# A change to a kernel

A Trainium2 kernel in Tile. Each change is traced through the code before it is run; then its result is given, and at the end why.

## The inputs

From the reference program:

~~~python
D_MODEL = 1024
BATCH = 1
SEQ = 256
DEPTH = 1
MEM_LEN = 256
DA_HEADS = 8
DA_DK = D_MODEL // (2 * DA_HEADS)
DA_DV = 2 * DA_DK
Q_BLOCK = 128
RET_HEADS = 4
RET_DV = D_MODEL // RET_HEADS
RET_DK = RET_DV // 2
RET_CHUNK = 128
MEM_HEADS = 4
MEM_DH = D_MODEL // MEM_HEADS
N_BRANCH = 3
BRANCH_W = D_MODEL
N_GROUPS = 4
EXPERTS_PER_GROUP = 4
N_EXPERTS = N_GROUPS * EXPERTS_PER_GROUP
EXPERT_TOPK = 2
D_FF_EXPERT = D_MODEL // 2
DEEPNORM_ALPHA = (2.0 * DEPTH) ** 0.25
DEEPNORM_BETA = (8.0 * DEPTH) ** -0.25
EPS = 1e-5
SPLIT_SIZES = (DA_HEADS * 2 * DA_DK, DA_HEADS * 2 * DA_DK, DA_HEADS * DA_DV,
               RET_HEADS * RET_DK, RET_HEADS * RET_DK, RET_HEADS * RET_DV, RET_HEADS * RET_DV,
               MEM_HEADS * MEM_DH, N_BRANCH * D_MODEL)
SPLIT_POINTS = tuple(int(v) for v in np.cumsum(SPLIT_SIZES)[:-1])
IN_WIDTH = int(sum(SPLIT_SIZES))
VALUE_SLOTS = (2, 5)
kernel_name = 'hybrid_diffattn_retention_memxattn_hmoe_deepnorm'
~~~

The reference program's inputs, by name, type and shape:

~~~text
x: float32 [1, 256, 1024]
mem: float32 [1, 256, 1024]
w_in: float32 [1, 1024, 10240]
b_gate: float32 [1, 3072]
w_mem_kv: float32 [1, 1024, 2048]
da_lambda: float32 [1, 4, 64]
da_norm_g: float32 [1, 128]
ret_gn_g: float32 [1, 1024]
ret_gn_b: float32 [1, 1024]
w_branch: float32 [1, 3, 1024, 1024]
w_o: float32 [1, 1024, 1024]
ln1_g: float32 [1, 1024]
ln1_b: float32 [1, 1024]
w_rg: float32 [1, 1024, 4]
b_rg: float32 [1, 4]
w_re: float32 [1, 1024, 16]
b_re: float32 [1, 16]
w1: float32 [1, 16, 1024, 512]
w3: float32 [1, 16, 1024, 512]
w2: float32 [1, 16, 512, 1024]
ln2_g: float32 [1, 1024]
ln2_b: float32 [1, 1024]
~~~

## The kernel

This version passes the check below. Parts that the changes do not touch are left out, as marked.

~~~python
import math
from contextlib import ExitStack
import concourse.bass as bass
import concourse.tile as tile
from concourse import mybir
from concourse._compat import with_exitstack
from concourse.masks import make_identity
F32 = mybir.dt.float32
F32R = mybir.dt.float32r
BF16 = mybir.dt.bfloat16
I32 = mybir.dt.int32
AF = mybir.ActivationFunctionType
OP = mybir.AluOpType
AX = mybir.AxisListType
PSUM = bass.MemoryType.PSUM
T, D = 256, 1024
KC = D // 128
NT = T // 128
ALPHA = 2.0 ** 0.25
EPS = 1e-5
LAM0 = 0.2
DA_H, RET_H, MEM_H = 8, 4, 4
NE = 16
FF = 512
SLOTS = 64
BIG = 1e30
RAW_BUFS = 8
HL_BUFS = 4
MEM_AT = (0, 1, 1, 2, 3, 5, 6, 7)
DA_AT = (0, 1, 2, 3, 5, 6, 7, 8, 10)
RET_AT = (0, 1, 2, 4)
AHEAD = (6,) * 16
SEL = 8
RW = (3, 4, 5)
G0 = (0, 1, 2, 3, 4, 5, 6, 7)
LO = 1
POOL = (0, 1, 4, 6)
GATHER = (10, 13, 17, 21, 25, 28, 32, 34)
BACK = (37, 40, 45, 50)
BACK0 = (48, 50, 52, 56)
TURN = 2
TURN1 = 4
PROD1 = 5
PROD = 3
SCAT = 3
ROWS = (4, 4, 19, 22)
SPREAD = (6, 9, 18, 21)
FINE = 16
HOT = (0, 10)
WARM = (8, 8, 28)
FALLBACK = True
class Weights:
    def __init__(self, nc, pools, halves, plain=(), pieces={}):
        self.nc = nc
        self.raw_p, self.hl_p, self.region = pools
# ... lines 56 to 60 left out
        self.raw, self.hl, self.where = {}, {}, {}
# ... lines 62 to 67 left out
    def load(self, where=None, parts=1):
        if self.loaded == len(self.halves) or (where is not None and where not in self.lent):
            return
        i = self.loaded
        parts = self.pieces.get(i, parts)
        if where is None:
            t = self.raw_p.tile([128, 4, 512], F32, name="raw")
        else:
            t = self.region(where, [128, 4, 512], name="lraw")
        for v, src in self.halves[i]:
            d = v(t)
            n = src.shape[1]
            s = max(1, n // parts)
            for k in range(0, n, s):
                self.nc.sync.dma_start(d[:, k:k + s], src[:, k:k + s])
        self.raw[i], self.where[i] = t, where
        self.loaded += 1
    def lend(self, where):
        self.lent.add(where)
        self.load(where)
    def take_back(self, where):
        self.lent.discard(where)
    def free(self, i):
        del self.raw[i]
        self.load(self.where[i])
    def view(self, j):
        return self.raw[j // 2][:, 2 * (j % 2):2 * (j % 2) + 2, :]
    def copy(self, limit):
        while self.copied < min(self.n, self.done + self.reach) and len(self.hl) < limit and self.copied // 2 in self.raw:
            j = self.copied
            self.copied += 1
            if j // 2 in self.plain:
                continue
            hi = self.hl_p.tile([128, 2, 512], F32R, name="hi")
            lo = self.hl_p.tile([128, 2, 512], F32R, name="lo")
            self.nc.scalar.copy(hi, self.view(j))
            self.hl[j] = (hi, lo)
    def rest(self, count):
        while self.ready < self.copied and count > 0:
            j = self.ready
            self.ready += 1
            if j // 2 in self.plain:
                continue
            count -= 1
            hi, lo = self.hl[j]
            eng = self.nc.gpsimd if j in self.pool else self.nc.vector
            eng.tensor_sub(lo, self.view(j), hi)
            if j % 2 == 1:
                self.free(j // 2)
    def fill(self, limit):
        self.rest(self.n)
        while True:
            c = self.copied
            self.copy(min(limit, len(self.hl) + 1))
            self.rest(self.n)
            if self.copied == c:
                return
    def parts(self, j):
        return (self.view(j),) if j // 2 in self.plain else self.hl[j]
    def used(self, j):
        self.done = j + 1
        if j // 2 in self.plain:
            if j % 2 == 1:
                self.free(j // 2)
        else:
            del self.hl[j]
def half_views(w):
    v = w.rearrange("(k p) n -> p k n", p=128)
    n = v.shape[1]
    return [[(lambda t: t, v[:, i:i + 4, :])] for i in range(0, n, 4)]
def down_halves(w2):
    v = w2.rearrange("(k p) n -> p k n", p=128)
    return [[(lambda t: t.rearrange("p (k m) n -> p k (m n)", m=2), v[:, i:i + 2, :])] for i in range(0, 4, 2)]
@with_exitstack
def tile_block(
# ... lines 143 to 151 left out
    w_branch: bass.AP,
    w_o: bass.AP,
    ln: bass.AP,
    w_r: bass.AP,
    b_r: bass.AP,
    w1: bass.AP,
    w3: bass.AP,
    w2: bass.AP,
    out: bass.AP,
):
    nc = tc.nc
    ctx.enter_context(tc.manual_schedule())
    consts = ctx.enter_context(tc.tile_pool(name="consts", bufs=1))
    reg = ctx.enter_context(tc.tile_pool(name="reg", bufs=1))
    raw_p = ctx.enter_context(tc.tile_pool(name="rawp", bufs=RAW_BUFS))
    hl_p = ctx.enter_context(tc.tile_pool(name="hlp", bufs=HL_BUFS))
    work = ctx.enter_context(tc.tile_pool(name="work", bufs=2))
    tags = {"mp": ("wA", 2), "row1": ("wA", 2), "row3": ("wB", 2), "sig": ("wB", 2), "mpT": ("wB", 2), "daT": ("wC", 2),
            "dao": ("wC", 2), "daa": ("wD", 2)}
    def temp(shape, name, dt=F32):
        tag, bufs = tags[name]
        return work.tile(shape, dt, name=name, tag=tag, bufs=bufs)
    small = ctx.enter_context(tc.tile_pool(name="small", bufs=2))
    psum = ctx.enter_context(tc.tile_pool(name="psum", bufs=4, space=PSUM))
    def region(i, shape, dt=F32, name="r"):
        return reg.tile(shape, dt, name=f"{name}_{i}", tag=f"R{i}")
    def bank(tag, shape, bufs=4):
        t = psum.tile([128, 512], F32, name=tag, tag=tag, bufs=bufs)
        if shape is None:
            return t
        a, b = shape
        return t.rearrange("p (a b) -> p a b", a=a)
# ... lines 184 to 187 left out
    def block(w, c0):
        return half_views(w[:, c0:c0 + 512])
    def add(kind, g, src, c0):
        names.append((kind, g))
        halves.extend(block(src, c0))
# ... lines 193 to 226 left out
    W = Weights(nc, (raw_p, hl_p, region), halves, plain, {len(halves) - i: 2 for i in range(1, FINE)})
    cols_t = consts.tile([128, 24 + 8 + 8 + 1 + 16], F32, name="cols_t")
    mraw = raw_p.tile([128, KC, T], F32, name="raw")
# ... lines 230 to 235 left out
    xraw = raw_p.tile([128, KC, T], F32, name="raw")
# ... lines 237 to 241 left out
    nc.scalar.dma_start(lam_t, bass.AP(tensor=da_lambda.tensor, offset=da_lambda.offset, ap=[[0, 128], [1, 256]]))
    def split_to(hi, lo, src, step):
        n = src.shape[1]
        for k in range(0, n, step):
            nc.scalar.copy(hi[:, k:k + step], src[:, k:k + step])
            nc.vector.tensor_sub(lo[:, k:k + step], src[:, k:k + step], hi[:, k:k + step])
    junk = consts.tile([128, 128], F32, name="junk")
# ... lines 249 to 265 left out
    ident = consts.tile([128, 128], F32, name="ident")
    make_identity(nc, ident)
    dist = reg.tile([128, 384], F32, name="dist", tag="dist")
# ... lines 269 to 276 left out
    decay = reg.tile([128, RET_H, 256], F32, name="decay", tag="sel")
    for h in range(RET_H):
        nc.scalar.activation(decay[:, h, :], rel, AF.Exp, scale=math.log(1.0 - 2.0 ** (-5.0 - h)))
    before = consts.tile([128, 128], BF16, name="before")
# ... lines 281 to 283 left out
    ones = consts.tile([128, 128], BF16, name="ones")
    nc.gpsimd.memset(ones, 1.0)
    lower = consts.tile([128, 4, 4], F32, name="lower")
# ... lines 287 to 289 left out
    mhalf = consts.tile([128, 2], F32, name="mhalf")
    nc.gpsimd.memset(mhalf, -0.5)
    slot1 = consts.tile([128, SLOTS], F32, name="slot1")
    nc.gpsimd.iota(slot1, pattern=[[1, SLOTS]], base=1, channel_multiplier=0, allow_small_or_imprecise_dtypes=True)
    lprod = temp([128, 2, 64], "daT")
    nc.vector.tensor_mul(lprod, lam_t[:, 0:4:2, :], lam_t[:, 1:4:2, :])
    lsum = small.tile([128, 2], F32, name="lsum", bufs=1)
    nc.vector.reduce_sum(lsum, lprod, axis=AX.X)
    lexp = small.tile([128, 2], F32, name="lexp", bufs=1)
    nc.scalar.activation(lexp, lsum, AF.Exp)
    neglam = consts.tile([128, 1], F32, name="neglam")
    nc.vector.tensor_sub(neglam, lexp[:, 1:2], lexp[:, 0:1])
    nc.vector.tensor_scalar(neglam, neglam, -LAM0, None, op0=OP.add)
    mm = {}
    def stationary(j, first, hi, lo, ah, al, k0):
        if first:
            mm[j // 4] = [bank("mm", (2, 256)) for _ in range(2)]
        for kk in range(2):
            k = k0 + kk
            for c in range(4):
                p = mm[j // 4][c // 2][:, c % 2, :]
                cs = slice(c * 128, c * 128 + 128)
                for i, (w, a) in enumerate(((hi, ah), (hi, al), (lo, ah))):
                    nc.tensor.matmul(p, w[:, kk, cs], a[:, k, :], start=(k == 0 and i == 0 and c % 2 == 0),
                                     stop=(k == KC - 1 and i == 2), skip_group_check=True)
    def moving(j, first, hi, lo, ah, al, k0):
        if first:
            mm[j // 4] = [bank("mm", None) for _ in range(2)]
        for kk in range(2):
            k = k0 + kk
            for t in range(NT):
                p = mm[j // 4][t]
                ts = slice(t * 128, t * 128 + 128)
                for i, (w, a) in enumerate(((hi, ah), (lo, ah), (hi, al))):
                    nc.tensor.matmul(p, a[:, k, ts], w[:, kk, :], start=(k == 0 and i == 0),
                                     stop=(k == KC - 1 and i == 2))
    R = {}
    R["mk"] = region(4, [128, KC, T], name="mk")
    R["mq"] = region(6, [128, KC, T], name="mq")
    R["mv"] = region(5, [128, NT, D], name="mv")
    def copy_out(dst, src, scale, eng):
        if eng == 0:
            nc.scalar.activation(dst, src, AF.Copy, scale=scale)
        elif scale == 1.0:
            nc.vector.tensor_copy(dst, src)
        else:
            nc.vector.tensor_scalar(dst, src, scale, None, op0=OP.mult)
    def evac_T(key, g, banks, scale):
        for i, p in enumerate(banks):
            c = 4 * g + 2 * i
            copy_out(R[key][:, c:c + 2, :], p, scale, i)
    def evac_rows(key, g, banks):
        for t, p in enumerate(banks):
            copy_out(R[key][:, t, 512 * g:512 * g + 512], p, 1.0, t)
# ... lines 344 to 352 left out
        elif kind in ("mv", "dv", "rv"):
# ... lines 354 to 383 left out
    def at(slot, f, *a):
        side.setdefault(slot, []).append((f, a))
    def rsqrt_eps(dst, src, scale=1.0):
        nc.vector.tensor_scalar(dst, src, scale, EPS, op0=OP.mult, op1=OP.add)
        nc.gpsimd.tensor_tensor(dst, dst, mhalf[:, 0:dst.shape[1]], op=OP.pow)
    M = {}
    def mem_scores(h, t):
        if t == 0:
            M[h, "s"] = bank("sd", (2, 256))
        for i in range(2):
            nc.tensor.matmul(M[h, "s"][:, t, :], R["mq"][:, 2 * h + i, t * 128:t * 128 + 128],
                             R["mk"][:, 2 * h + i, :], start=(i == 0), stop=(i == 1))
    def mem_max(h):
        s = M[h, "s"]
        st = M[h, "st"] = small.tile([128, 4, 2], F32, name="mst")
        nc.vector.reduce_max(st[:, 0, :], s, axis=AX.X)
        nc.vector.tensor_scalar(st[:, 1, :], st[:, 0, :], -1.0, None, op0=OP.mult)
    def mem_exp(h):
        s, st = M.pop((h, "s")), M[h, "st"]
        p = M[h, "p"] = temp([128, 2, 256], "mp")
        for t in range(NT):
            nc.scalar.activation(p[:, t, :], s[:, t, :], AF.Exp, bias=st[:, 1, t:t + 1], accum_out=st[:, 2, t:t + 1])
    def mem_norm(h):
        p, st = M[h, "p"], M.pop((h, "st"))
        nc.vector.reciprocal(st[:, 3, :], st[:, 2, :])
        for t in range(NT):
            nc.vector.tensor_scalar(p[:, t, :], p[:, t, :], st[:, 3, t:t + 1], None, op0=OP.mult)
    def mem_transpose(h):
        p = M.pop((h, "p"))
        b = bank("sd", (2, 256))
        for m in range(2):
            for t in range(NT):
                nc.tensor.transpose(b[:, m, t * 128:t * 128 + 128], p[:, t, m * 128:m * 128 + 128], ident)
        pT = temp([128, 2, 256], "mpT")
        nc.scalar.copy(pT, b)
        M[h, "pT"] = pT
    def mem_av(h, e):
        if e == 0:
            M[h, "y"] = bank("sd", (2, 256))
        for m in range(2):
            c = 256 * h + 128 * e
            nc.tensor.matmul(M[h, "y"][:, e, :], R["mv"][:, m, c:c + 128], M[h, "pT"][:, m, :],
                             start=(m == 0), stop=(m == 1))
        if e == 1:
            y = M.pop((h, "y"))
            if h == 0:
                R["ym"] = region(7, [128, KC, T], name="ym")
            nc.vector.tensor_copy(R["ym"][:, 2 * h:2 * h + 2, :], y)
    A = {}
# ... lines 433 to 447 left out
    def da_max(h):
        z = A[h, "z"]
        st = A[h, "st"] = small.tile([128, 4, 4], F32, name="dst")
        nc.vector.reduce_max(st[:, 0, 0:2], z[:, :, 0:256], axis=AX.X)
        nc.vector.reduce_max(st[:, 0, 2:4], z[:, :, 256:384], axis=AX.X)
        nc.vector.tensor_scalar(st[:, 1, :], st[:, 0, :], -1.0, None, op0=OP.mult)
    def da_exp(h):
        z, st = A[h, "z"], A[h, "st"]
        for i in range(4):
            ks = slice(0, 256) if i < 2 else slice(256, 384)
            nc.scalar.activation(z[:, i % 2, ks], z[:, i % 2, ks], AF.Exp, bias=st[:, 1, i:i + 1],
                                 accum_out=st[:, 2, i:i + 1])
    def da_combine(h):
        z, st = A.pop((h, "z")), A.pop((h, "st"))
        nc.vector.reciprocal(st[:, 3, :], st[:, 2, :])
        nc.vector.tensor_scalar(st[:, 0, 0:4:2], st[:, 3, 1:4:2], neglam, None, op0=OP.mult)
        a = temp([128, 384], "daa")
        for t, ks in ((0, slice(0, 256)), (1, slice(256, 384))):
            nc.vector.tensor_scalar(a[:, ks], z[:, 1, ks], st[:, 0, 2 * t:2 * t + 1], None, op0=OP.mult)
            nc.vector.scalar_tensor_tensor(a[:, ks], z[:, 0, ks], st[:, 3, 2 * t:2 * t + 1], a[:, ks],
                                           op0=OP.mult, op1=OP.add)
        A[h, "a"] = a
    def da_transpose(h):
        a = A.pop((h, "a"))
        b = bank("sd", None)
        for i in range(3):
            nc.tensor.transpose(b[:, i * 128:i * 128 + 128], a[:, i * 128:i * 128 + 128], ident)
        aT = temp([128, 384], "daT")
        nc.scalar.copy(aT, b[:, 0:384])
        A[h, "aT"] = aT
    def da_av(h):
        aT = A.pop((h, "aT"))
        vs = slice(128 * h, 128 * h + 128)
        b = bank("sd", None)
        nc.tensor.matmul(b[:, 0:128], aT[:, 256:384], R["dv"][:, 0, vs], start=True, stop=True)
        for m in range(2):
            nc.tensor.matmul(b[:, 128:256], aT[:, 128 * m:128 * m + 128], R["dv"][:, m, vs], start=(m == 0),
                             stop=(m == 1))
        st = small.tile([128, 2], F32, name="dss")
        for t in range(NT):
            nc.scalar.activation(junk, b[:, 128 * t:128 * t + 128], AF.Square, accum_out=st[:, t:t + 1])
        A[h, "av"], A[h, "ss"] = b, st
    def da_rms(h):
        rs = A[h, "rs"] = small.tile([128, 2], F32, name="drs")
        rsqrt_eps(rs, A.pop((h, "ss")), 1.0 / 128)
    def da_scale(h):
        b, rs = A.pop((h, "av")), A.pop((h, "rs"))
        o = A[h, "o"] = temp([128, 2, 128], "dao")
        for t in range(NT):
            nc.vector.tensor_scalar(o[:, t, :], b[:, 128 * t:128 * t + 128], rs[:, t:t + 1], None, op0=OP.mult)
    def da_out(h):
        o = A.pop((h, "o"))
        b = bank("sd", None)
        for t in range(NT):
            nc.tensor.transpose(b[:, 128 * t:128 * t + 128], o[:, t, :], ident)
        if h == 0:
            R["yd"] = region(6, [128, KC, T], name="yd")
        nc.vector.tensor_scalar(R["yd"][:, h, :], b[:, 0:256], cols_t[:, 40:41], 1.0 - LAM0, op0=OP.mult, op1=OP.mult)
    G = {}
    def ret_scores(h):
        b = bank("sd", None)
        nc.tensor.matmul(b[:, 0:256], R["rk"][:, h, 0:128], R["rq"][:, h, :], start=True, stop=True)
        nc.tensor.matmul(b[:, 256:384], R["rk"][:, h, 128:256], R["rq"][:, h, 128:256], start=True, stop=True)
        s = temp([128, 384], "daa")
        nc.vector.tensor_mul(s[:, 0:256], b[:, 0:256], decay[:, h, :])
        nc.vector.tensor_mul(s[:, 256:384], b[:, 256:384], decay[:, h, 0:128])
        G[h, "s"] = s
    def ret_av(h):
# ... lines 516 to 521 left out
        mv = G[h, "mv"] = small.tile([128, 2, 2], F32, name="bnm")
        rs = G[h, "rs"] = small.tile([128, 2], F32, name="bnr")
        for t in range(NT):
            bs = small.tile([128, 6], F32, name="bns")
# ... lines 526 to 529 left out
    def ret_norm(h):
        b, mv, rs = G.pop((h, "av")), G.pop((h, "mv")), G.pop((h, "rs"))
        o = G[h, "o"] = temp([128, 2, 256], "mp")
        for t in range(NT):
            nc.vector.tensor_scalar(o[:, t, :], b[:, t, :], mv[:, t, 0:1], rs[:, t:t + 1], op0=OP.subtract,
                                    op1=OP.mult)
    def ret_out(h):
        o = G.pop((h, "o"))
        b = bank("sd", (2, 256))
        for e in range(2):
            for t in range(NT):
                nc.tensor.transpose(b[:, e, t * 128:t * 128 + 128], o[:, t, e * 128:e * 128 + 128], ident)
        if h == 0:
            R["yr"] = region(7, [128, KC, T], name="yr")
        for e in range(2):
            c = 2 * h + e
            nc.scalar.activation(R["yr"][:, c, :], b[:, e, :], AF.Identity, scale=cols_t[:, 24 + c:25 + c],
                                 bias=cols_t[:, 32 + c:33 + c])
    def late_loads():
        R["xt"] = region(5, [128, NT, D], name="xt")
        nc.gpsimd.dma_start(R["xt"], x[0].rearrange("(t p) d -> p t d", p=128))
        R["ln1"] = region(4, [128, 2, D], name="ln1")
        nc.gpsimd.dma_start(R["ln1"], bass.AP(tensor=ln.tensor, offset=ln.offset, ap=[[0, 128], [1, 2 * D]]))
        R["wr"] = temp([128, KC, 20], "daa")
        nc.gpsimd.dma_start(R["wr"], w_r.rearrange("(k p) n -> p k n", p=128))
        t = reg.tile([128, 384], F32, name="route", tag="dist")
        R["wrg"] = t[:, 0:320].rearrange("p (k a n) -> p k a n", k=KC, a=2)
        R["wsum"] = t[:, 320:360].rearrange("p (a n) -> p a n", a=2)
        R["br"] = t[:, 360:380]
        nc.gpsimd.dma_start(R["br"], bass.AP(tensor=b_r.tensor, offset=b_r.offset, ap=[[0, 128], [1, 20]]))
    def router_scale():
        wrg = R["wrg"]
        for n in range(2):
            c = 41 + 8 * n
            nc.vector.tensor_mul(wrg[:, :, n, :], R["wr"], cols_t[:, c:c + 8, None].to_broadcast([128, KC, 20]))
    def router_sums():
        b = bank("sd", None)
        nc.gpsimd.memset(junk, 1.0)
        for k in range(KC):
            nc.tensor.matmul(b[:, 0:40], junk, R["wrg"][:, k].rearrange("p a n -> p (a n)"), start=(k == 0),
                             stop=(k == KC - 1))
        wsum = R["wsum"]
        nc.vector.tensor_copy(wsum, b[:, 0:40].rearrange("p (a n) -> p a n", a=2))
        nc.vector.tensor_add(wsum[:, 1, :], wsum[:, 1, :], R["br"])
    slot = {}
    for gi, (kind, g) in enumerate(names):
        slot[kind, g] = 4 * gi
    def done(kind, g):
        return slot[kind, g] + 4
# ... lines 579 to 594 left out
    def split_y(key, k):
        if k == 0:
            R["fh"] = region(8, [128, KC, T], F32R, name="fh")
            R["fl"] = region(9, [128, KC, T], F32R, name="fl")
        src = R[key]
        nc.scalar.copy(R["fh"][:, k:k + 2, :], src[:, k:k + 2, :])
        nc.vector.tensor_sub(R["fl"][:, k:k + 2, :], src[:, k:k + 2, :], R["fh"][:, k:k + 2, :])
    for key, b in (("ym", "b2"), ("yd", "b0"), ("yr", "b1")):
# ... lines 603 to 622 left out
    for j in range(nproj):
        kind, g = names[j // 4]
        first = j % 4 == 0
# ... lines 626 to 628 left out
        if kind[0] == "m" and kind != "mq":
            ah, al = mh, ml
        elif kind[0] == "b":
            ah, al = R["fh"], R["fl"]
        else:
            ah, al = xh, xl
        f = moving if kind in ("mv", "dv", "rv") else stationary
        f(j, first, hi, lo, ah, al, 2 * (j % 4))
        W.used(j)
        if j % 4 == 3:
            evac(kind, g, mm.pop(j // 4))
        W.fill(HL_BUFS)
        for fn, a in side.pop(j, []):
            fn(*a)
    assert not side
    xt, ln1, wrg, wsum = R["xt"], R["ln1"], R["wrg"], R["wsum"]
    W.pool = [nproj + 8 + i for i in POOL]
    z = [[bank("mm", None) for _ in range(2)] for _ in range(NT)]
    x1 = region(6, [128, NT, D], name="x1")
    x1h = region(8, [128, NT, D], F32R, "x1h")
    x1l = region(9, [128, NT, D], F32R, "x1l")
    preT = region(2, [128, KC, T], name="preT")
    L = small.tile([128, NT, 20], F32, name="L", bufs=1)
    def wo_mm(i, t):
        hi, lo = W.parts(nproj + i)
        hf = (i // 2) % 2
        for kk in range(2):
            k = 4 * (i // 4) + 2 * (i % 2) + kk
            ts = slice(t * 128, t * 128 + 128)
            for n, (w, a) in enumerate(((hi, R["oh"]), (lo, R["oh"]), (hi, R["ol"]))):
                nc.tensor.matmul(z[t][hf], a[:, k, ts], w[:, kk, :], start=(k == 0 and n == 0),
                                 stop=(k == KC - 1 and n == 2))
    def ln_stats(src, prep=None):
        st = small.tile([128, 2, 6], F32, name="lnst")
        mv = small.tile([128, 2], F32, name="lnmv")
        rs = small.tile([128, 1], F32, name="lnrs")
        for h in range(2):
            if prep:
                prep(h)
            nc.vector.bn_stats(st[:, h, :], src[h])
        nc.vector.bn_aggr(mv, st)
        rsqrt_eps(rs, mv[:, 1:2])
        return mv, rs
    def halves_of(a):
        return [a[:, 0:512], a[:, 512:1024]]
    def ln1_stats(t):
        v = halves_of(xt[:, t])
        return ln_stats(v, lambda h: nc.vector.scalar_tensor_tensor(v[h], v[h], ALPHA, z[t][h], op0=OP.mult, op1=OP.add))
    lb = [None, None]
    def pre_T(t, h):
        b = bank("sd", (4, 128))
        for i in range(4):
            k = 4 * h + i
            nc.tensor.transpose(b[:, i, :], xt[:, t, k * 128:k * 128 + 128], ident)
        nc.scalar.copy(preT[:, 4 * h:4 * h + 4, t * 128:t * 128 + 128], b)
    def raw_logits(t, h):
        if h == 0:
            lb[t] = bank("sd", None)
        for k in range(4 * h, 4 * h + 4):
            nc.tensor.matmul(lb[t][:, 0:20], preT[:, k, t * 128:t * 128 + 128], wrg[:, k, 0, :], start=(k == 0),
                             stop=(k == KC - 1))
    def logits(t, mv, rs):
        nrs = small.tile([128, 1], F32, name="nrs")
        nc.vector.tensor_scalar(nrs, rs, -1.0, None, op0=OP.mult)
        q = small.tile([128, 20], F32, name="lq")
        nc.vector.scalar_tensor_tensor(q, wsum[:, 0, :], mv[:, 0:1], lb[t][:, 0:20], op0=OP.mult, op1=OP.subtract)
        nc.vector.scalar_tensor_tensor(L[:, t, :], q, nrs, wsum[:, 1, :], op0=OP.mult, op1=OP.add)
    def warm(n):
        wp = bank("sd", None)
        for i in range(n):
            nc.tensor.matmul(wp[:, 0:128], ones, ones, start=True, stop=True)
    nc.scalar.activation(junk[:, 0:1], cols_t[:, 0:1], AF.Exp)
    nc.vector.tensor_scalar(junk, ident, ALPHA, None, op0=OP.mult)
    for i in range(4):
        for t in range(NT):
            wo_mm(i, t)
        W.used(nproj + i)
        W.fill(HL_BUFS)
    for r in (3, 10, 7):
        W.lend(r)
    W.take_back(3)
    for i in range(4, 8):
        wo_mm(i, 0)
    g1, b1 = halves_of(ln1[:, 0]), halves_of(ln1[:, 1])
    s0 = ln1_stats(0)
    d, v = halves_of(x1[:, 0]), halves_of(xt[:, 0])
    for h in range(2):
        nc.vector.scalar_tensor_tensor(d[h], v[h], s0[0][:, 0:1], g1[h], op0=OP.subtract, op1=OP.mult)
    for h in range(2):
        nc.vector.scalar_tensor_tensor(d[h], d[h], s0[1], b1[h], op0=OP.mult, op1=OP.add)
    for i in range(4, 8):
        wo_mm(i, 1)
        W.used(nproj + i)
        if i == 5:
            pre_T(0, 0)
        elif i == 6:
            pre_T(0, 1)
            raw_logits(0, 0)
        if i < 6:
            W.copy(HL_BUFS)
            W.rest(1)
    W.lend(0)
    W.lend(1)
    raw_logits(0, 1)
    def x1_parts(t, h, eng):
        hs = slice(512 * h, 512 * h + 512)
        nc.scalar.copy(x1h[:, t, hs], x1[:, t, hs])
        if eng:
            eng.tensor_sub(x1l[:, t, hs], x1[:, t, hs], x1h[:, t, hs])
    x1_parts(0, 0, None)
    x1_parts(0, 1, nc.gpsimd)
    W.copy(3)
    s1 = ln1_stats(1)
    logits(0, *s0)
    nc.vector.tensor_sub(x1l[:, 0, 0:512], x1[:, 0, 0:512], x1h[:, 0, 0:512])
    acc = [None, None]
    def acc_init(t):
        acc[t] = [bank("mm", None) for _ in range(2)]
        for h in range(2):
            nc.tensor.matmul(acc[t][h], junk, x1[:, t, 512 * h:512 * h + 512], start=True, stop=True)
    pre_T(1, 0)
    warm(WARM[0])
    pre_T(1, 1)
    raw_logits(1, 0)
    raw_logits(1, 1)
    acc_init(0)
    shift1 = small.tile([128, 1], F32, name="shift")
    nc.vector.scalar_tensor_tensor(shift1, s1[0][:, 0:1], -1.0, s1[1], op0=OP.mult, op1=OP.mult)
    d, v = halves_of(x1[:, 1]), halves_of(xt[:, 1])
    nc.scalar.activation(d[0], v[0], AF.Identity, scale=s1[1], bias=shift1)
    nc.vector.scalar_tensor_tensor(d[1], v[1], s1[0][:, 0:1], g1[1], op0=OP.subtract, op1=OP.mult)
    logits(1, *s1)
    nc.gpsimd.tensor_mul(d[0], d[0], g1[0])
    nc.gpsimd.tensor_add(d[0], d[0], b1[0])
    W.copy(HL_BUFS)
    x1_parts(1, 0, nc.gpsimd)
    warm(WARM[1])
    def st_tile(shape, name, dt=F32):
        return small.tile(shape, dt, name=name, bufs=1)
    Lg = L.rearrange("p t (g i) -> p (t g) i", i=4)
    vi = Lg[:, :, :, None].to_broadcast([128, 10, 4, 4])
    vj = Lg[:, :, None, :].to_broadcast([128, 10, 4, 4])
    gt = temp([128, 10, 4, 4], "daT")
    eq = temp([128, 10, 4, 4], "daa")
    nc.vector.tensor_tensor(eq, vj, vi, op=OP.is_equal)
    nc.vector.tensor_tensor(gt, vj, vi, op=OP.is_gt)
    nc.vector.tensor_mul(eq, eq, lower[:, None, :, :].to_broadcast([128, 10, 4, 4]))
    nc.vector.tensor_add(gt, gt, eq)
    rank = st_tile([128, NT, 5, 4], "rank")
# ... lines 778 to 792 left out
    place = consts.tile([128, NT, NE], F32, name="place")
    nc.vector.scalar_tensor_tensor(place, pb[:, 0:32].rearrange("p (t e) -> p t e", t=NT), 1.0, Af, op0=OP.add,
                                   op1=OP.mult)
    counts = consts.tile([128, NE + 1], I32, name="counts")
    cnt_f = st_tile([128, NE + 1], "cnt_f")
    nc.vector.tensor_copy(cnt_f[:, 0:NE], pb[:, 32:48])
    Q = {}
# ... lines 800 to 808 left out
        of = Q["o"] = o.rearrange("p n t g e -> p n t (g e)")
# ... lines 810 to 816 left out
        nc.vector.reduce_sum(top, ev, axis=AX.X)
# ... lines 818 to 820 left out
    def weights_2():
        nc.vector.reduce_max(cnt_f[:, NE:], cnt_f[:, 0:NE], axis=AX.X)
        gsum = st_tile([128, NT], "gsum")
        nc.vector.reduce_sum(gsum, Q["gex"], axis=AX.X)
        nc.vector.tensor_copy(counts, cnt_f)
        den = st_tile([128, NT], "den")
        nc.vector.scalar_tensor_tensor(den, Q["e2"], 1.0, gsum, op0=OP.add, op1=OP.mult)
        cc = Q["cc"] = st_tile([128, 2, NT], "cc")
        nc.vector.reciprocal(cc[:, 0], den)
        nc.vector.tensor_mul(cc[:, 1], cc[:, 0], Q["e2"])
    def weights_3():
        nc.scalar.activation(junk[:, 0:1], cols_t[:, 0:1], AF.Silu)
        of, ev, cc = Q["o"], Q["ev"], Q["cc"]
        for n in range(2):
            nc.vector.tensor_mul(ev[:, n], of[:, n], cc[:, n, :, None].to_broadcast([128, NT, 16]))
        nc.vector.tensor_add(ev[:, 0], ev[:, 0], ev[:, 1])
        Cw = Q["Cw"] = late_t[:, 128:192].rearrange("p (t e n) -> p t e n", t=NT, e=NE)
        nc.vector.tensor_copy(Cw[:, :, :, 0], ev[:, 0])
        nc.vector.tensor_sub(Cw[:, :, :, 1], ev[:, 0], Cw[:, :, :, 0])
    B = {}
    def batch_select(key, entries):
        s = reg.tile([128, NT, 4, 2, SLOTS], F32R, name="sel", tag="sel")
        if entries[0][0] != entries[1][0]:
            e0 = entries[0][0]
            for t in range(NT):
                nc.vector.tensor_tensor(s[:, t, :, 0, :], slot1[:, None, :].to_broadcast([128, 4, SLOTS]),
                                        place[:, t, e0:e0 + 4, None].to_broadcast([128, 4, SLOTS]), op=OP.is_equal)
        else:
            for i, (e, base) in enumerate(entries):
                q = small.tile([128, NT], F32, name="plc")
                nc.vector.tensor_scalar(q, place[:, :, e], -float(base), None, op0=OP.add)
                nc.vector.tensor_tensor(s[:, :, i, 0, :], slot1[:, None, :].to_broadcast([128, NT, SLOTS]),
                                        q[:, :, None].to_broadcast([128, NT, SLOTS]), op=OP.is_equal)
        B[key, "S"] = s
    pair_regions = (2, 4, 3)
    def batch_gather(key, i):
        if (key, "xg", 0) not in B:
            for n in range(2):
                r = pair_regions[(2 * key + n) % 3]
                B[key, "xg", n] = region(r, [128, KC, 2, 2, SLOTS], F32R, "xg")
        k0, part = 2 * (i // 2), i % 2
        src = x1l if part else x1h
        s = B[key, "S"]
        b = bank("sd", (2, 256))
        for kk in range(2):
            k = k0 + kk
            for t in range(NT):
                nc.tensor.matmul(b[:, kk, :], src[:, t, k * 128:k * 128 + 128], s[:, t, :, 0, :], start=(t == 0),
                                 stop=(t == 1))
        v = b.rearrange("p k (e s) -> p k e s", e=4)
        for n in range(2):
            dst = B[key, "xg", n][:, k0:k0 + 2, :, part, :]
            if key == 0 and n == 1 and i in G0:
                nc.vector.tensor_copy(dst, v[:, :, 2 * n:2 * n + 2, :])
            else:
                nc.scalar.copy(dst, v[:, :, 2 * n:2 * n + 2, :])
    c_ring = st_tile([128, 8], "cring")
    def batch_dup(key):
        for t in range(NT):
            nc.gpsimd.tensor_copy(B[key, "S"][:, t, :, 1, :], B[key, "S"][:, t, :, 0, :])
    def batch_back(key, i, e):
        s = B[key, "S"].rearrange("p t e a s -> p t e (a s)")
        b = bank("sd", None)
        for t in range(NT):
            nc.tensor.matmul(b[:, t * 128:t * 128 + 128], s[:, t, i, :], ident_r, start=True, stop=True)
        for t in range(NT):
            nc.tensor.matmul(b[:, 256:258], s[:, t, i, :], Q["Cw"][:, t, e, :], start=(t == 0), stop=(t == 1))
        B[key, "ST", i] = E["st"][:, 4 * (key % 2) + i, :]
        nc.scalar.copy(B[key, "ST", i], b[:, 0:256])
        n = 4 * (key % 2) + i
        B[key, "c", i] = c_ring[:, n:n + 1]
        nc.vector.reduce_sum(B[key, "c", i], b[:, 256:258], axis=AX.X)
    y_ring = region(5, [128, 2, 2, 512], F32R, "y")
    E = {"ny": 0}
    def up(wq, j0, key, i, r, n, extra=None):
        p = bank("sd", None)
        for q in range(4):
            ws = wq.parts(j0 + q)
            for kk in range(2):
                k = 2 * q + kk
                a = B[key, "xg", i // 2][:, k, i % 2].rearrange("p a s -> p (a s)")
                for m, w in enumerate(ws):
                    nc.tensor.matmul(p, a, w[:, kk, :], start=(k == 0 and m == 0), stop=(k == KC - 1 and m == 1))
            wq.used(j0 + q)
            if q == 3:
                low = temp([128, 512], "mpT")
                nc.scalar.copy(low[64:128], p[64:128])
                nc.vector.tensor_add(r[64 * n:64 * n + 64], p[0:64], low[64:128])
            if extra:
                extra(q)
            wq.fill(HL_BUFS)
    def hidden(r):
        hm = temp([128, 4, SLOTS], "daa")
        h = {}
        def turn():
            p = h["p"] = bank("sd", (4, 128))
            for f in range(4):
                nc.tensor.transpose(p[:, f, :], r[:, f * 128:f * 128 + 128], ident)
        def gate():
            sh = h["sh"] = temp([128, 4, SLOTS], "dao")
            nc.scalar.activation(sh, h["p"][:, :, 0:SLOTS], AF.Silu)
        def product():
            nc.vector.tensor_mul(hm, h["sh"], h["p"][:, :, SLOTS:128])
        return hm, turn, gate, product
    def down(wq, j0, hm, c, extra=None):
        y = y_ring[:, E["ny"] % 2]
        E["ny"] += 1
        p = bank("sd", None)
        for k in range(4):
            w, = wq.parts(j0 + k)
            for m in range(2):
                nc.tensor.matmul(p[64 * m:64 * m + 64, :], hm[:, k], w[:, m, :], start=k == 0, stop=k == 3,
                                 skip_group_check=True)
            wq.used(j0 + k)
            if k == 3:
                nc.scalar.activation(y[:, 0], p, AF.Copy, scale=c)
                nc.vector.scalar_tensor_tensor(y[:, 1], p, c, y[:, 0], op0=OP.mult, op1=OP.subtract)
            if extra:
                extra(k)
            wq.fill(HL_BUFS)
        return y
    def scatter(y, st, ts=(0, 1), wide=False):
        order = [(t, n) for n in range(2) for t in ts] if wide else [(t, n) for t in ts for n in range(2)]
        for t, n in order:
            for m in range(2):
                rs = slice(64 * m, 64 * m + 64)
                nc.tensor.matmul(acc[t][m], st[rs, t * 128:t * 128 + 128], y[rs, n, :], start=False, stop=True,
                                 skip_group_check=True)
    late = {}
    def when(e, s, f, *a):
        late.setdefault(12 * e + s, []).append((f, a))
    def pieces(e, s0):
        def f(q):
            for fn, a in late.pop(12 * e + s0 + q, []):
                fn(*a)
        return f
    for b in range(4):
        first = 4 * b - 4
        if b:
            when(first, SEL, batch_select, b, [(4 * b + i, 0) for i in range(4)])
            for i, n in enumerate(GATHER):
                when(first, n, batch_gather, b, i)
            when(first, 30, batch_dup, b)
        for i in range(4):
            when(first, (BACK if b else BACK0)[i], batch_back, b, i, 4 * b + i)
    batch_select(0, [(i, 0) for i in range(4)])
    nc.vector.scalar_tensor_tensor(d[1], d[1], s1[1], b1[1], op0=OP.mult, op1=OP.add)
    x1_parts(1, 1, nc.vector)
    for i in (0, 2, 1, 3):
        batch_gather(0, i)
    W.rest(LO)
    for i in (4, 6, 5, 7):
        batch_gather(0, i)
    late_t = reg.tile([128, 384], F32R, name="late", tag="dist")
    ident_r = late_t[:, 0:128]
    nc.gpsimd.tensor_copy(ident_r, ident)
    nc.gpsimd.memset(late_t[:, 192:320].bitcast(F32), 1.0)
    batch_dup(0)
    W.fill(HL_BUFS)
    for s, f in zip(RW, (weights_1, weights_2, weights_3)):
        when(-1, s, f)
    j = nproj + 8
    def last_init():
        acc_init(1)
        E["st"] = region(6, [128, 8, T], F32R, "st")
    rows = {}
    def load_row(i):
        rows[i] = temp([1, 512], ("row1", "row3")[i % 2])
        nc.gpsimd.dma_start(rows[i], bass.AP(tensor=ln.tensor, offset=ln.offset + 2 * D + 512 * i, ap=[[1, 1], [1, 512]]))
    def spread(i):
        b = bank("sd", None)
        nc.tensor.matmul(b, late_t[0:1, 192:320].bitcast(F32), rows[i], start=True, stop=True)
        nc.scalar.copy(ln2.rearrange("p a (b n) -> p (a b) n", b=2)[:, i, :], b)
    r = temp([128, 512], "mp")
    up(W, j, 0, 0, r, 0, pieces(-1, 0))
    last_init()
    up(W, j + 4, 0, 0, r, 1, pieces(-1, 4))
    j += 8
    hm, turn, gate, product = hidden(r)
    prev = None
    for e in range(NE):
        W.reach = AHEAD[e]
        last = e + 1 == NE
        if e == 10:
            for i, q in enumerate(ROWS):
                when(e, q, load_row, i)
        if e == 11:
            ln2 = region(3, [128, 2, D], name="ln2")
            for i, q in enumerate(SPREAD):
                when(e, q, spread, i)
        if not last:
            when(e, TURN, turn)
            when(e, PROD, gate)
            when(e, PROD, product)
            if prev:
                when(e, SCAT, scatter, *prev)
            n = (e + 1) // 4, (e + 1) % 4
            r = temp([128, 512], "mp")
            up(W, j, *n, r, 0, pieces(e, 0))
            j += 4
        else:
            warm(HOT[1])
        mid = hm
        if e + 2 == NE:
            up(W, j, *n, r, 1, pieces(e, 8))
            j += 4
            hm, turn, gate, product = hidden(r)
            when(e, TURN1, turn)
            when(e, PROD1, gate)
            when(e, PROD1, product)
        y = down(W, j, mid, B[e // 4, "c", e % 4], pieces(e, 4))
        j += 4
        before, prev = prev, (y, B[e // 4, "ST", e % 4])
        if e + 2 < NE:
            up(W, j, *n, r, 1, pieces(e, 8))
            j += 4
            hm, turn, gate, product = hidden(r)
    scatter(*before)
    scatter(*prev, wide=True)
    assert j == W.n and not late
    if FALLBACK:
        most = nc.values_load(counts[0:1, NE:NE + 1], min_val=0, max_val=T)
        with tc.If(most > SLOTS, preferred_fallthrough_block=False):
            for e in range(NE):
                cnt = nc.values_load(counts[0:1, e:e + 1], min_val=0, max_val=T)
                with tc.If(cnt > SLOTS, preferred_fallthrough_block=False):
                    key = 6 + 3 * e
                    batch_select(key, [(e, SLOTS * i) for i in range(4)])
                    batch_dup(key)
                    for i in range(8):
                        batch_gather(key, i)
                    for i in range(4):
                        batch_back(key, i, e)
                    for i in range(1, 4):
                        wq = Weights(nc, (raw_p, hl_p, region), ups[e] + downs[e], (4, 5))
                        for _ in range(RAW_BUFS):
                            wq.load()
                        wq.fill(HL_BUFS)
                        r = temp([128, 512], "mp")
                        up(wq, 0, key, i, r, 0)
                        up(wq, 4, key, i, r, 1)
                        hm, turn, gate, product = hidden(r)
# ... lines 1063 to 1065 left out
                        y = down(wq, 8, hm, B[key, "c", i])
                        scatter(y, B[key, "ST", i])
    f = region(8, [128, NT, D], name="f")
    def shift(mv, rs):
        d = small.tile([128, 1], F32, name="shift")
        nc.vector.scalar_tensor_tensor(d, mv[:, 0:1], -1.0, rs, op0=OP.mult, op1=OP.mult)
        return d
    def norm(t, h, rs, d):
        nc.scalar.activation(acc[t][h], acc[t][h], AF.Identity, scale=rs, bias=d)
    def scale(t, h, eng):
        hs = slice(512 * h, 512 * h + 512)
        nc.vector.tensor_mul(f[:, t, hs], acc[t][h], ln2[:, 0, hs])
        eng.tensor_add(f[:, t, hs], f[:, t, hs], ln2[:, 1, hs])
        nc.sync.dma_start(out[0, 128 * t:128 * t + 128, hs], f[:, t, hs])
    D0 = []
    s0 = ln_stats(acc[0])
    s1 = ln_stats(acc[1], lambda h: D0.append(shift(*s0)) if h == 1 else None)
# ... lines 1083 to 1091 left out
def kernel(**inputs):
# ... lines 1093 to 1100 left out
    ln = np.concatenate([v["ln1_g"], v["ln1_b"], v["ln2_g"], v["ln2_b"]], axis=0)
# ... lines 1102 to 1108 left out
    for name, a in feeds.items():
        a = np.ascontiguousarray(a)
        arrays[f"in_{name}_dram"] = a
        args.append(nc.dram_tensor(f"in_{name}_dram", a.shape, mybir.dt.from_np(a.dtype), kind="ExternalInput").ap())
    args.append(nc.dram_tensor("out_0_dram", (1, T, D), F32, kind="ExternalOutput").ap())
# ... lines 1114 to 1118 left out
~~~

## The check

Each version is built for the chip and then run in the instruction-level simulator with its race detector on. The run must end, and the outputs must be finite and agree with the reference within bounds. A version can fail by a data race, a semaphore race, a deadlock, NaN or inf, wrong values, a read of memory that it has not written, or a refusal by the build. The simulator fills memory that was never written with NaN and refuses most reads of bytes that still belong to an earlier tile. Tile gives a tile its slot at its first write; tiles of one tag take their slots in the order in which the code first writes them, while other ready work may be reordered; a deadlock over slots is found when the kernel is built.

## Change 1, to the kernel above

~~~diff
--- before.py
+++ after.py
@@ -36,14 +36,14 @@
 LO = 1
 POOL = (0, 1, 4, 6)
 GATHER = (10, 13, 17, 21, 25, 28, 32, 34)
-BACK = (37, 40, 45, 50)
+BACK = (37, 40, 45, 52)
 BACK0 = (48, 50, 52, 56)
 TURN = 2
 TURN1 = 4
 PROD1 = 5
 PROD = 3
 SCAT = 3
-ROWS = (4, 4, 19, 22)
+ROWS = 4
 SPREAD = (6, 9, 18, 21)
 FINE = 16
 HOT = (0, 10)
@@ -166,7 +166,7 @@
     raw_p = ctx.enter_context(tc.tile_pool(name="rawp", bufs=RAW_BUFS))
     hl_p = ctx.enter_context(tc.tile_pool(name="hlp", bufs=HL_BUFS))
     work = ctx.enter_context(tc.tile_pool(name="work", bufs=2))
-    tags = {"mp": ("wA", 2), "row1": ("wA", 2), "row3": ("wB", 2), "sig": ("wB", 2), "mpT": ("wB", 2), "daT": ("wC", 2),
+    tags = {"mp": ("wA", 2), "row3": ("wB", 2), "sig": ("wB", 2), "mpT": ("wB", 2), "daT": ("wC", 2),
             "dao": ("wC", 2), "daa": ("wD", 2)}
     def temp(shape, name, dt=F32):
         tag, bufs = tags[name]
@@ -644,7 +644,7 @@
     xt, ln1, wrg, wsum = R["xt"], R["ln1"], R["wrg"], R["wsum"]
     W.pool = [nproj + 8 + i for i in POOL]
     z = [[bank("mm", None) for _ in range(2)] for _ in range(NT)]
-    x1 = region(6, [128, NT, D], name="x1")
+    x1 = xt
     x1h = region(8, [128, NT, D], F32R, "x1h")
     x1l = region(9, [128, NT, D], F32R, "x1l")
     preT = region(2, [128, KC, T], name="preT")
@@ -704,29 +704,30 @@
             wo_mm(i, t)
         W.used(nproj + i)
         W.fill(HL_BUFS)
-    for r in (3, 10, 7):
+    for r in (3, 10, 7, 6):
         W.lend(r)
     W.take_back(3)
     for i in range(4, 8):
         wo_mm(i, 0)
     g1, b1 = halves_of(ln1[:, 0]), halves_of(ln1[:, 1])
     s0 = ln1_stats(0)
-    d, v = halves_of(x1[:, 0]), halves_of(xt[:, 0])
-    for h in range(2):
-        nc.vector.scalar_tensor_tensor(d[h], v[h], s0[0][:, 0:1], g1[h], op0=OP.subtract, op1=OP.mult)
-    for h in range(2):
-        nc.vector.scalar_tensor_tensor(d[h], d[h], s0[1], b1[h], op0=OP.mult, op1=OP.add)
+    d = halves_of(x1[:, 0])
     for i in range(4, 8):
         wo_mm(i, 1)
         W.used(nproj + i)
-        if i == 5:
+        if i == 4:
             pre_T(0, 0)
-        elif i == 6:
+        elif i == 5:
             pre_T(0, 1)
             raw_logits(0, 0)
         if i < 6:
             W.copy(HL_BUFS)
             W.rest(1)
+        if i == 5:
+            for h in range(2):
+                nc.vector.scalar_tensor_tensor(d[h], d[h], s0[0][:, 0:1], g1[h], op0=OP.subtract, op1=OP.mult)
+            for h in range(2):
+                nc.vector.scalar_tensor_tensor(d[h], d[h], s0[1], b1[h], op0=OP.mult, op1=OP.add)
     W.lend(0)
     W.lend(1)
     raw_logits(0, 1)
@@ -754,9 +755,9 @@
     acc_init(0)
     shift1 = small.tile([128, 1], F32, name="shift")
     nc.vector.scalar_tensor_tensor(shift1, s1[0][:, 0:1], -1.0, s1[1], op0=OP.mult, op1=OP.mult)
-    d, v = halves_of(x1[:, 1]), halves_of(xt[:, 1])
-    nc.scalar.activation(d[0], v[0], AF.Identity, scale=s1[1], bias=shift1)
-    nc.vector.scalar_tensor_tensor(d[1], v[1], s1[0][:, 0:1], g1[1], op0=OP.subtract, op1=OP.mult)
+    d = halves_of(x1[:, 1])
+    nc.scalar.activation(d[0], d[0], AF.Identity, scale=s1[1], bias=shift1)
+    nc.vector.scalar_tensor_tensor(d[1], d[1], s1[0][:, 0:1], g1[1], op0=OP.subtract, op1=OP.mult)
     logits(1, *s1)
     nc.gpsimd.tensor_mul(d[0], d[0], g1[0])
     nc.gpsimd.tensor_add(d[0], d[0], b1[0])
@@ -838,18 +839,19 @@
         nc.vector.tensor_copy(Cw[:, :, :, 0], ev[:, 0])
         nc.vector.tensor_sub(Cw[:, :, :, 1], ev[:, 0], Cw[:, :, :, 0])
     B = {}
+    E = {"ny": 0, "sel": reg.tile([128, 1024], F32R, name="sel", tag="sel")}
     def batch_select(key, entries):
-        s = reg.tile([128, NT, 4, 2, SLOTS], F32R, name="sel", tag="sel")
+        s = E["sel"][:, 0:512].rearrange("p (t i s) -> p t i s", t=NT, i=4)
         if entries[0][0] != entries[1][0]:
             e0 = entries[0][0]
             for t in range(NT):
-                nc.vector.tensor_tensor(s[:, t, :, 0, :], slot1[:, None, :].to_broadcast([128, 4, SLOTS]),
+                nc.vector.tensor_tensor(s[:, t], slot1[:, None, :].to_broadcast([128, 4, SLOTS]),
                                         place[:, t, e0:e0 + 4, None].to_broadcast([128, 4, SLOTS]), op=OP.is_equal)
         else:
             for i, (e, base) in enumerate(entries):
                 q = small.tile([128, NT], F32, name="plc")
                 nc.vector.tensor_scalar(q, place[:, :, e], -float(base), None, op0=OP.add)
-                nc.vector.tensor_tensor(s[:, :, i, 0, :], slot1[:, None, :].to_broadcast([128, NT, SLOTS]),
+                nc.vector.tensor_tensor(s[:, :, i], slot1[:, None, :].to_broadcast([128, NT, SLOTS]),
                                         q[:, :, None].to_broadcast([128, NT, SLOTS]), op=OP.is_equal)
         B[key, "S"] = s
     pair_regions = (2, 4, 3)
@@ -865,7 +867,7 @@
         for kk in range(2):
             k = k0 + kk
             for t in range(NT):
-                nc.tensor.matmul(b[:, kk, :], src[:, t, k * 128:k * 128 + 128], s[:, t, :, 0, :], start=(t == 0),
+                nc.tensor.matmul(b[:, kk, :], src[:, t, k * 128:k * 128 + 128], s[:, t], start=(t == 0),
                                  stop=(t == 1))
         v = b.rearrange("p k (e s) -> p k e s", e=4)
         for n in range(2):
@@ -874,24 +876,20 @@
                 nc.vector.tensor_copy(dst, v[:, :, 2 * n:2 * n + 2, :])
             else:
                 nc.scalar.copy(dst, v[:, :, 2 * n:2 * n + 2, :])
-    c_ring = st_tile([128, 8], "cring")
-    def batch_dup(key):
-        for t in range(NT):
-            nc.gpsimd.tensor_copy(B[key, "S"][:, t, :, 1, :], B[key, "S"][:, t, :, 0, :])
+    c_ring = st_tile([128, 4], "cring")
     def batch_back(key, i, e):
-        s = B[key, "S"].rearrange("p t e a s -> p t e (a s)")
         b = bank("sd", None)
         for t in range(NT):
-            nc.tensor.matmul(b[:, t * 128:t * 128 + 128], s[:, t, i, :], ident_r, start=True, stop=True)
-        for t in range(NT):
-            nc.tensor.matmul(b[:, 256:258], s[:, t, i, :], Q["Cw"][:, t, e, :], start=(t == 0), stop=(t == 1))
-        B[key, "ST", i] = E["st"][:, 4 * (key % 2) + i, :]
-        nc.scalar.copy(B[key, "ST", i], b[:, 0:256])
-        n = 4 * (key % 2) + i
-        B[key, "c", i] = c_ring[:, n:n + 1]
-        nc.vector.reduce_sum(B[key, "c", i], b[:, 256:258], axis=AX.X)
-    y_ring = region(5, [128, 2, 2, 512], F32R, "y")
-    E = {"ny": 0}
+            s = B[key, "S"][:, t, i, :]
+            nc.tensor.matmul(b[0:64, t * 128:t * 128 + 128], s, ident_r, start=True, stop=True)
+            nc.tensor.matmul(b[0:64, 256 + 2 * t:258 + 2 * t], s, Q["Cw"][:, t, e, :], start=True, stop=True)
+        st = E["sel"][:, 512:1024] if i < 2 else E["st"]
+        st = B[key, "ST", i] = st[:, 256 * (i % 2):256 * (i % 2) + 256]
+        c = B[key, "c", i] = c_ring[:, i:i + 1]
+        for m in range(2):
+            rs = slice(64 * m, 64 * m + 64)
+            nc.scalar.copy(st[rs], b[0:64, 0:256])
+            nc.vector.reduce_sum(c[rs], b[0:64, 256:260], axis=AX.X)
     def up(wq, j0, key, i, r, n, extra=None):
         p = bank("sd", None)
         for q in range(4):
@@ -903,7 +901,6 @@
                     nc.tensor.matmul(p, a, w[:, kk, :], start=(k == 0 and m == 0), stop=(k == KC - 1 and m == 1))
             wq.used(j0 + q)
             if q == 3:
-                low = temp([128, 512], "mpT")
                 nc.scalar.copy(low[64:128], p[64:128])
                 nc.vector.tensor_add(r[64 * n:64 * n + 64], p[0:64], low[64:128])
             if extra:
@@ -923,7 +920,9 @@
             nc.vector.tensor_mul(hm, h["sh"], h["p"][:, :, SLOTS:128])
         return hm, turn, gate, product
     def down(wq, j0, hm, c, extra=None):
-        y = y_ring[:, E["ny"] % 2]
+        if "y" not in E:
+            E["y"] = region(5, [128, 2, 2, 512], F32R, "y")
+        y = E["y"][:, E["ny"] % 2]
         E["ny"] += 1
         p = bank("sd", None)
         for k in range(4):
@@ -960,7 +959,6 @@
             when(first, SEL, batch_select, b, [(4 * b + i, 0) for i in range(4)])
             for i, n in enumerate(GATHER):
                 when(first, n, batch_gather, b, i)
-            when(first, 30, batch_dup, b)
         for i in range(4):
             when(first, (BACK if b else BACK0)[i], batch_back, b, i, 4 * b + i)
     batch_select(0, [(i, 0) for i in range(4)])
@@ -971,29 +969,25 @@
     W.rest(LO)
     for i in (4, 6, 5, 7):
         batch_gather(0, i)
-    late_t = reg.tile([128, 384], F32R, name="late", tag="dist")
+    late_t = reg.tile([128, 192], F32R, name="late", tag="dist")
     ident_r = late_t[:, 0:128]
     nc.gpsimd.tensor_copy(ident_r, ident)
-    nc.gpsimd.memset(late_t[:, 192:320].bitcast(F32), 1.0)
-    batch_dup(0)
     W.fill(HL_BUFS)
     for s, f in zip(RW, (weights_1, weights_2, weights_3)):
         when(-1, s, f)
     j = nproj + 8
-    def last_init():
-        acc_init(1)
-        E["st"] = region(6, [128, 8, T], F32R, "st")
-    rows = {}
-    def load_row(i):
-        rows[i] = temp([1, 512], ("row1", "row3")[i % 2])
-        nc.gpsimd.dma_start(rows[i], bass.AP(tensor=ln.tensor, offset=ln.offset + 2 * D + 512 * i, ap=[[1, 1], [1, 512]]))
+    def load_rows():
+        nc.gpsimd.dma_start(rows, bass.AP(tensor=ln.tensor, offset=ln.offset + 2 * D, ap=[[512, 4], [1, 512]]))
     def spread(i):
         b = bank("sd", None)
-        nc.tensor.matmul(b, late_t[0:1, 192:320].bitcast(F32), rows[i], start=True, stop=True)
+        nc.tensor.matmul(b, ident[0:4, i:i + 1].to_broadcast([4, 128]), rows, start=True, stop=True)
         nc.scalar.copy(ln2.rearrange("p a (b n) -> p (a b) n", b=2)[:, i, :], b)
     r = temp([128, 512], "mp")
+    E["st"] = temp([128, 512], "mp", F32R)
+    low = temp([128, 512], "mpT")
+    rows = temp([4, 512], "row3")
     up(W, j, 0, 0, r, 0, pieces(-1, 0))
-    last_init()
+    acc_init(1)
     up(W, j + 4, 0, 0, r, 1, pieces(-1, 4))
     j += 8
     hm, turn, gate, product = hidden(r)
@@ -1002,8 +996,7 @@
         W.reach = AHEAD[e]
         last = e + 1 == NE
         if e == 10:
-            for i, q in enumerate(ROWS):
-                when(e, q, load_row, i)
+            when(e, ROWS, load_rows)
         if e == 11:
             ln2 = region(3, [128, 2, D], name="ln2")
             for i, q in enumerate(SPREAD):
@@ -1015,7 +1008,6 @@
             if prev:
                 when(e, SCAT, scatter, *prev)
             n = (e + 1) // 4, (e + 1) % 4
-            r = temp([128, 512], "mp")
             up(W, j, *n, r, 0, pieces(e, 0))
             j += 4
         else:
@@ -1046,7 +1038,6 @@
                 with tc.If(cnt > SLOTS, preferred_fallthrough_block=False):
                     key = 6 + 3 * e
                     batch_select(key, [(e, SLOTS * i) for i in range(4)])
-                    batch_dup(key)
                     for i in range(8):
                         batch_gather(key, i)
                     for i in range(4):
@@ -1056,7 +1047,6 @@
                         for _ in range(RAW_BUFS):
                             wq.load()
                         wq.fill(HL_BUFS)
-                        r = temp([128, 512], "mp")
                         up(wq, 0, key, i, r, 0)
                         up(wq, 4, key, i, r, 1)
                         hm, turn, gate, product = hidden(r)
~~~

### Trace

1. The diff, in order.
- Constants: `BACK[3]` goes from 50 to 52; `ROWS` becomes a scalar. Tag "row1" leaves wA.
- `x1 = xt`: x1 moves from region 6 to region 5, and layer norm 1 works in place.
- Region 6 is lent to the weight stream. `pre_T(0,·)` moves one step earlier, and the token-0 normalisation moves to i == 5.
- `E["sel"]`, one [128,1024] F32R tile, holds S in columns 0:512 and two ST tiles in 512:1024. `batch_dup` goes.
- `c_ring` shrinks to 4 columns. `batch_back` writes PSUM partitions 0:64 and copies them to both halves.
- `low`, `r`, `E["st"]` and `rows` become single tiles (wB, wA, wA, wB). `y` is made inside `down`, in region 5.
- `late_t` shrinks to 192 columns. `load_rows` is one DMA, and `spread` uses an identity column.
- The fallback loses its own `r` and the dup.

2. In-place x1: does a reader of the un-normalised xt come after the overwrite? For t=0, `ln1_stats(0)` writes v in place and takes its statistics. `pre_T(0,0)` is issued at i=4 and `pre_T(0,1)` at i=5; the writes to `d` follow under the second `if i == 5`. Both transposes precede them in the code, so Tile makes VectorE wait for those PE reads. `raw_logits` reads preT, not xt. For t=1, `pre_T(1,0)` and `pre_T(1,1)` come before the Identity activation on `d[0]`. `d[1]` is completed by the line after `batch_select(0,...)`, ahead of `x1_parts(1,1)` and `acc_init(1)`. `acc_init(0)` follows all t=0 writes. Every reader gets the intended version.

3. Does moving the transposes forward create a cycle? PE issues wo_mm(4..7,0), then wo_mm(4,1), then transposes waiting on VectorE's `v*ALPHA+z[0]`. That needs only the wo_mm(·,0) results, already issued. The weight parts for 4..7 must exist before `wo_mm(i,0)`, and `W.fill(HL_BUFS)` made them earlier. ScalarE's preT copies wait on the transposes; the following `W.copy` waits for hi slots freed by earlier matmuls. No edge points backward.

4. Region 6 on loan. Its earlier tiles are mq and yd. The b0 projection reads yd through `split_y`, done before the wo loop. Could the left-out `oh`/`ol` be in region 6? The old x1 was written to that single-slot tag while wo_mm(·,1) still had to read oh and ol; that would have deadlocked the passing kernel, so they are elsewhere. Each later load into the slot comes from `free(i)`, after the previous half's last use, and halves load in consumption order. The sync queue therefore never waits on a later load.

5. Region 5: y's first write is in `down` at e=0, k=3. xt's last reader is `acc_init(1)`, between the first two `up` calls. xt is 2·1024·4 = 8192 bytes per partition, and y is 2·2·512·4 = 8192. The slot is released in time.

6. S is now shared by batches: does `batch_select(b)` overwrite S before `batch_back(b-1,3)` reads it? Keys are 12e+s. For b=0, BACK0 gives keys 0, 2, 4, 8. `batch_select(1)` is also at key 8, but the b=0 iteration appends `batch_back(0,3)` first and lists run in order. For b=1 the backs are at 37, 40, 45, 52; select(2) is at 56. For b=3 the last back is 96+52=148, with no select after it. Gathers (58 onward for b=2) follow their own select. Safe at each trip.

7. ST and c are single-buffered across batches. Expert e scatters at 12(e+1)+3.
- Experts 0, 1, 2, 3 scatter at 15, 27, 39, 51.
- Batch 1 rewrites ST 0..3 at 37, 40, 45, 52.

The last pair is 51 against 52, which the old 50 would have broken. c: expert 3's `down` runs at keys 40..43, before the rewrite at 52; expert 2's at 28..31, before 45. In the final batch expert 15's values survive until the scatter after the loop. `B[1,"c",0]` is set at 37, and `down(4)` is called after that. The tiles are the same objects, so the write-after-read waits are tracked.

8. `batch_back` arithmetic. The stationary S[:,t,i,:] is [128,64] and the moving ident_r is [128,128], so b[0:64, 128t:128t+128] is [slot, token]: with t=0,1 it fills 0:256. Cw products go to 256:258 and 258:260. All four are `start=True, stop=True`, and the Trainium skill says such a start clears bits, not data, so earlier columns in the bank survive. `reduce_sum` over 256:260 adds hi and lo of both token tiles, equal to the old accumulated sum. PSUM rows 64:128 are never read.
The copies move 0:64 to 64:128. Is that shift legal? Start partitions are 0 and 64, with equal counts of 64; the kept line `r[64 * n:64 * n + 64]` from `p[0:64]` already shifts on VectorE. For a shift on ScalarE the skill does not say, but nothing printed rules it out. ScalarE and VectorE touch one bank, which Tile serialises.

9. One `r`: can `up` overwrite it before `turn` reads it? At key 12e+2 `turn` emits its transposes in `extra(2)`; the write of r[0:64] is at q==3. At e=14 the old turn is again at slot 2, the second half is written in the next `up`, and the new turn comes at slot 4 in `down`. `low` is assigned before the first `up`; only rows 64:128 are written and read.

10. Slots: wA holds r and E["st"], wB holds low and rows; no printed line requests another of either tag afterwards. weights_1 is partly left out. It runs at key -9, between r's first write and E["st"]'s at key 4; a short-lived wA tile there would still find the second slot. The work and sel footprints do not grow. The "sel" slot was decay, 4·256=1024 elements, matching the new 1024.

11. `spread`: rows takes [[512,4],[1,512]] from offset 2D, the four halves of ln2 in order. The identity column i over partitions 0:4, stride 0 over 128 columns, sums to row i exactly; K=4 on both operands, both F32. Step 0 in a stationary operand is the one new form; the skill states no bar on it for fp32. The DMA at 124 precedes the spreads at 138, 141, 150, 153. `late_t` needs 128+64=192 columns, as allocated.

12. Fallback: r, low, y and E["st"] all exist, and it starts after the last scatter. Its select rewrites S before its own gathers, and i=0..3 fill four distinct ST places. No stale read appears.

13. Weighing: no fault was followed to a failure. The riskiest access is batch_back(b,3) rewriting E["st"] columns 256:512 at key 52, closed by `BACK = (37, 40, 45, 52)` against `SCAT = 3` at key 51. Remaining doubt lies in the broadcast stationary operand and the ScalarE partition shift. The forecast is a pass.

Verdict before the run: it passes the check (chance of passing: 82 in 100).

### Result

The version passed the check.

## Why change 1 passed

A near version deadlocked:

~~~text
DeadlockException: Deadlock detected!
Tile mpT_6235 (needed by I-6236, InstTensorCopy from kernel.py::905) is waiting for a slot of tag 'wB' of pool 'work' (bufs=2); all of that tag's slots are held by row3_6161, row3_6163.
Tile raw_6242 (needed by I-6243, InstDMACopy from kernel.py::82) is waiting for a slot of tag 'raw' (without tag= or offset=, a tile's tag is its name) of pool 'rawp' (bufs=8); all of that tag's slots are held by raw_5932, raw_5962, raw_6016, raw_6027, raw_6040, raw_6095, raw_6184, raw_6213.
If the tiles on a line above must be live at the same time, raise bufs= for their tag or give some of them another tag.
  line 1107, in kernel: with tile.TileContext(nc) as tc:
~~~

From that version to this one:

~~~diff
--- before.py
+++ after.py
@@ -37,5 +37,5 @@
 POOL = (0, 1, 4, 6)
 GATHER = (10, 13, 17, 21, 25, 28, 32, 34)
-BACK = (37, 40, 45, 50)
+BACK = (37, 40, 45, 52)
 BACK0 = (48, 50, 52, 56)
 TURN = 2
@@ -44,5 +44,5 @@
 PROD = 3
 SCAT = 3
-ROWS = (4, 4, 19, 22)
+ROWS = 4
 SPREAD = (6, 9, 18, 21)
 FINE = 16
@@ -902,5 +902,4 @@
             wq.used(j0 + q)
             if q == 3:
-                low = temp([128, 512], "mpT")
                 nc.scalar.copy(low[64:128], p[64:128])
                 nc.vector.tensor_add(r[64 * n:64 * n + 64], p[0:64], low[64:128])
@@ -971,22 +970,21 @@
     for i in (4, 6, 5, 7):
         batch_gather(0, i)
-    late_t = reg.tile([128, 384], F32R, name="late", tag="dist")
+    late_t = reg.tile([128, 192], F32R, name="late", tag="dist")
     ident_r = late_t[:, 0:128]
     nc.gpsimd.tensor_copy(ident_r, ident)
-    nc.gpsimd.memset(late_t[:, 192:320].bitcast(F32), 1.0)
     W.fill(HL_BUFS)
     for s, f in zip(RW, (weights_1, weights_2, weights_3)):
         when(-1, s, f)
     j = nproj + 8
-    rows = {}
-    def load_row(i):
-        rows[i] = temp([1, 512], "row3")
-        nc.gpsimd.dma_start(rows[i], bass.AP(tensor=ln.tensor, offset=ln.offset + 2 * D + 512 * i, ap=[[1, 1], [1, 512]]))
+    def load_rows():
+        nc.gpsimd.dma_start(rows, bass.AP(tensor=ln.tensor, offset=ln.offset + 2 * D, ap=[[512, 4], [1, 512]]))
     def spread(i):
         b = bank("sd", None)
-        nc.tensor.matmul(b, late_t[0:1, 192:320].bitcast(F32), rows[i], start=True, stop=True)
+        nc.tensor.matmul(b, ident[0:4, i:i + 1].to_broadcast([4, 128]), rows, start=True, stop=True)
         nc.scalar.copy(ln2.rearrange("p a (b n) -> p (a b) n", b=2)[:, i, :], b)
     r = temp([128, 512], "mp")
     E["st"] = temp([128, 512], "mp", F32R)
+    low = temp([128, 512], "mpT")
+    rows = temp([4, 512], "row3")
     up(W, j, 0, 0, r, 0, pieces(-1, 0))
     acc_init(1)
@@ -999,6 +997,5 @@
         last = e + 1 == NE
         if e == 10:
-            for i, q in enumerate(ROWS):
-                when(e, q, load_row, i)
+            when(e, ROWS, load_rows)
         if e == 11:
             ln2 = region(3, [128, 2, D], name="ln2")
~~~

The place most easily broken is tag "wB", which has two slots. In the near version `rows[i] = temp([1, 512], "row3")` made a new wB tile for each of four rows, and `up` made another with `low = temp([128, 512], "mpT")`. The message shows the result: the mpT tile of an `InstTensorCopy` waits for wB while row3_6161 and row3_6163 hold both slots. A row is released only after its `spread` matmul. Rows 0 and 1 are loaded at key 124 and spread at keys 138 and 141; before the first of those spreads, two `up` calls reach their last step, at keys 131 and 135, and each needs its own `low`. The raw line in the message is likely a consequence: all eight raw slots wait for later consumers.

Here `low = temp([128, 512], "mpT")` and `rows = temp([4, 512], "row3")` stand once, before the first `up`. They take the two wB slots, and every later `up` and `spread` reuses those objects, so no printed line asks for a third.

The second tight spot is the shared ST. Expert 3 scatters at key 48+3=51, and `BACK = (37, 40, 45, 52)` rewrites its half at 52. With 50, the rewrite would precede the scatter in code order; the near version still had 50, but deadlocked first, so that effect is not run.

The trace in hindsight. The forecast was right. Step 10 decided it, counting low and rows as wB's only tiles; step 7 closed the ST order with 51 against 52. Step 10 rests partly on left-out weights_1, and step 4 infers the regions of oh and ol, whose lines are not printed. The reason step 4 gives does not follow: no printed line makes wo_mm(·,1) wait for the old x1, so that write could have waited for those matmuls without a deadlock. The result settles, for build and simulator, step 8's ScalarE copy from partitions 0:64 to 64:128 and step 11's broadcast stationary operand; neither is settled for the chip.

To carry over. When loop-made tiles sharing a two-slot tag become single tiles, count the tiles of that tag live between a load and its last read. When a double-buffered ring becomes single, compare the key of each rewrite with the key of the old value's last reader.
